# Weight staging buffers moved from a nine-slot rotating pool to one persistent arena tile indexed by a counter

A Trainium2 kernel in Tile, reviewed for correctness before it was run.

## The reference

~~~python
import jax
import jax.numpy as jnp
from jax import lax
import numpy as np
D_MODEL = 1024
BATCH = 1
SEQ = 256
DEPTH = 2
HEAD_DIM = 64
BLOCK = 128
NORM_EPS = 1e-6
FOX_HEADS = 4
FORGET_BIAS_MEAN = 2.0
SWA_Q_HEADS = 4
SWA_KV_HEADS = 2
SWA_GROUP = SWA_Q_HEADS // SWA_KV_HEADS
SWA_WINDOW = 128
MLA_HEADS = 4
MLA_Q_LORA = 256
MLA_KV_LORA = 128
MLA_NOPE_DIM = 64
MLA_ROPE_DIM = 32
MLA_V_DIM = 64
ROPE_THETA = 10000.0
DIL_HEADS = 4
DIL_PATTERNS = ((128, 1), (512, 4), (2048, 16))
MIX_WIDTH = (FOX_HEADS + SWA_Q_HEADS + DIL_HEADS) * HEAD_DIM + MLA_HEADS * MLA_V_DIM
IN_SIZES = (
    FOX_HEADS * HEAD_DIM, FOX_HEADS * HEAD_DIM, FOX_HEADS * HEAD_DIM, FOX_HEADS,
    SWA_Q_HEADS * HEAD_DIM, SWA_KV_HEADS * HEAD_DIM, SWA_KV_HEADS * HEAD_DIM,
    MLA_Q_LORA, MLA_KV_LORA, MLA_ROPE_DIM,
    DIL_HEADS * HEAD_DIM, DIL_HEADS * HEAD_DIM, DIL_HEADS * HEAD_DIM,
)
N_IN = sum(IN_SIZES)
FFN_DIM = 3584
N_EXPERTS = 8
TOP_K = 2
N_DENSE = (DEPTH + 1) // 2
N_MOE = DEPTH // 2
kernel_name = "hybrid_parallel_heads_fox_swa_mla_dilated_moe"
def rms_norm(x, g):
    xf = x.astype(jnp.float32)
    y = xf * lax.rsqrt(jnp.mean(xf * xf, axis=-1, keepdims=True) + NORM_EPS)
    return (y * g.astype(jnp.float32)).astype(x.dtype)
def to_heads(t, n_heads):
    B, S, _ = t.shape
    return t.reshape(B, S, n_heads, -1).transpose(0, 2, 1, 3)
def from_heads(t):
    B, H, S, d = t.shape
    return t.transpose(0, 2, 1, 3).reshape(B, S, H * d)
def alibi_slopes():
    n = SWA_Q_HEADS + DIL_HEADS
    return 2.0 ** (-8.0 * jnp.arange(1, n + 1, dtype=jnp.float32) / n)
def rope(t, positions):
    half = t.shape[-1] // 2
    inv_freq = ROPE_THETA ** (-jnp.arange(half, dtype=jnp.float32) / half)
    ang = positions[:, None, :, None].astype(jnp.float32) * inv_freq
    cos, sin = jnp.cos(ang), jnp.sin(ang)
    t1 = t[..., :half].astype(jnp.float32)
    t2 = t[..., half:].astype(jnp.float32)
    return jnp.concatenate([t1 * cos - t2 * sin, t2 * cos + t1 * sin], axis=-1).astype(t.dtype)
def causal_dense_attention(q, k, v, scale, log_decay=None):
    B, H, S, dq = q.shape
    nb = S // BLOCK
    key_pos = jnp.arange(S)
    xs = {"i": jnp.arange(nb), "q": jnp.moveaxis(q.reshape(B, H, nb, BLOCK, dq), 2, 0)}
    if log_decay is not None:
        xs["d"] = jnp.moveaxis(log_decay.reshape(B, H, nb, BLOCK), 2, 0)
    def one_block(blk):
        s = jnp.einsum("bhqd,bhkd->bhqk", blk["q"], k).astype(jnp.float32) * scale
        if "d" in blk:
            s = s + blk["d"][..., :, None] - log_decay[..., None, :]
        q_pos = blk["i"] * BLOCK + jnp.arange(BLOCK)
        s = jnp.where(key_pos[None, :] <= q_pos[:, None], s, -jnp.inf)
        p = jax.nn.softmax(s, axis=-1)
        return jnp.einsum("bhqk,bhkd->bhqd", p.astype(v.dtype), v)
    out = lax.map(one_block, xs)
    return jnp.moveaxis(out, 0, 2).reshape(B, H, S, v.shape[-1])
def banded_attention(q, k, v, span, slopes, dist_unit, scale):
    B, K, G, L, dh = q.shape
    dv = v.shape[-1]
    nb = -(-L // BLOCK)
    pad = nb * BLOCK - L
    q = jnp.pad(q, ((0, 0), (0, 0), (0, 0), (0, pad), (0, 0))).reshape(B, K, G, nb, BLOCK, dh)
    kv_pad = ((0, 0), (0, 0), (BLOCK, pad), (0, 0))
    k = jnp.pad(k, kv_pad).reshape(B, K, nb + 1, BLOCK, dh)
    v = jnp.pad(v, kv_pad).reshape(B, K, nb + 1, BLOCK, dv)
    k_band = jnp.concatenate([k[:, :, :-1], k[:, :, 1:]], axis=3)
    v_band = jnp.concatenate([v[:, :, :-1], v[:, :, 1:]], axis=3)
    s = jnp.einsum("bkgnqd,bknjd->bkgnqj", q, k_band).astype(jnp.float32) * scale
    dist = BLOCK + jnp.arange(BLOCK)[:, None] - jnp.arange(2 * BLOCK)[None, :]
    key_idx = (jnp.arange(nb)[:, None] - 1) * BLOCK + jnp.arange(2 * BLOCK)[None, :]
    valid = ((dist >= 0) & (dist <= span))[None] & (key_idx >= 0)[:, None, :]
    s = s - slopes.astype(jnp.float32)[None, :, :, None, None, None] * (dist * dist_unit).astype(jnp.float32)
    s = jnp.where(valid, s, -jnp.inf)
    m = jnp.max(s, axis=-1, keepdims=True)
    p = jnp.exp(s - m)
    l = jnp.sum(p, axis=-1, keepdims=True)
    o = jnp.einsum("bkgnqj,bknjd->bkgnqd", (p / l).astype(v.dtype), v_band)
    lse = (m + jnp.log(l))[..., 0]
    o = o.reshape(B, K, G, nb * BLOCK, dv)[:, :, :, :L]
    lse = lse.reshape(B, K, G, nb * BLOCK)[:, :, :, :L]
    return o, lse
def fox_mixer(q, k, v, f_logit, b_forget):
    qh, kh, vh = to_heads(q, FOX_HEADS), to_heads(k, FOX_HEADS), to_heads(v, FOX_HEADS)
    log_f = jax.nn.log_sigmoid(f_logit.astype(jnp.float32) + b_forget.astype(jnp.float32))
    cum = jnp.cumsum(jnp.transpose(log_f, (0, 2, 1)), axis=-1)
    return from_heads(causal_dense_attention(qh, kh, vh, HEAD_DIM ** -0.5, cum))
def swa_sink_mixer(q, k, v, sink, slopes):
    B, S, _ = q.shape
    qh = q.reshape(B, S, SWA_KV_HEADS, SWA_GROUP, HEAD_DIM).transpose(0, 2, 3, 1, 4)
    kh, vh = to_heads(k, SWA_KV_HEADS), to_heads(v, SWA_KV_HEADS)
    o, lse = banded_attention(qh, kh, vh, SWA_WINDOW - 1,
                              slopes.reshape(SWA_KV_HEADS, SWA_GROUP), 1, HEAD_DIM ** -0.5)
    sink = sink.astype(jnp.float32).reshape(SWA_KV_HEADS, SWA_GROUP)[None, :, :, None]
    o = o * jax.nn.sigmoid(lse - sink)[..., None].astype(o.dtype)
    return o.transpose(0, 3, 1, 2, 4).reshape(B, S, SWA_Q_HEADS * HEAD_DIM)
def mla_mixer(c_q, c_kv, k_rope, positions, q_norm, w_q_up, kv_norm, w_kv_up):
    B, S, _ = c_q.shape
    q = to_heads(rms_norm(c_q, q_norm) @ w_q_up, MLA_HEADS)
    kv = to_heads(rms_norm(c_kv, kv_norm) @ w_kv_up, MLA_HEADS)
    q = jnp.concatenate([q[..., :MLA_NOPE_DIM], rope(q[..., MLA_NOPE_DIM:], positions)], axis=-1)
    k_r = rope(k_rope[:, None], positions)
    k = jnp.concatenate([kv[..., :MLA_NOPE_DIM],
                         jnp.broadcast_to(k_r, (B, MLA_HEADS, S, MLA_ROPE_DIM))], axis=-1)
    o = causal_dense_attention(q, k, kv[..., MLA_NOPE_DIM:], (MLA_NOPE_DIM + MLA_ROPE_DIM) ** -0.5)
    return from_heads(o)
def by_residue(t, dil):
    B, H, S, d = t.shape
    return t.reshape(B, H, S // dil, dil, d).transpose(0, 1, 3, 2, 4).reshape(B, H * dil, S // dil, d)
def dilated_mixer(q, k, v, slopes):
    B, S, _ = q.shape
    qh, kh, vh = to_heads(q, DIL_HEADS), to_heads(k, DIL_HEADS), to_heads(v, DIL_HEADS)
    outs, lses = [], []
    for window, dil in DIL_PATTERNS:
        L = S // dil
        o, lse = banded_attention(by_residue(qh, dil)[:, :, None], by_residue(kh, dil), by_residue(vh, dil),
                                  window // dil, jnp.repeat(slopes, dil)[:, None], dil, HEAD_DIM ** -0.5)
        outs.append(o[:, :, 0].reshape(B, DIL_HEADS, dil, L, HEAD_DIM).transpose(0, 1, 3, 2, 4)
                    .reshape(B, DIL_HEADS, S, HEAD_DIM))
        lses.append(lse[:, :, 0].reshape(B, DIL_HEADS, dil, L).transpose(0, 1, 3, 2).reshape(B, DIL_HEADS, S))
    w = jax.nn.softmax(jnp.stack(lses), axis=0)
    o = jnp.sum(w[..., None].astype(qh.dtype) * jnp.stack(outs), axis=0)
    return from_heads(o)
def swiglu(t, w_gate, w_up, w_down):
    return (jax.nn.silu(t @ w_gate) * (t @ w_up)) @ w_down
def moe_swiglu(h, router, w_gate, w_up, w_down):
    B, S, D = h.shape
    t = h.reshape(B * S, D)
    logits = (t @ router).astype(jnp.float32)
    top_val, top_idx = lax.top_k(logits, TOP_K)
    gates = jax.nn.softmax(top_val, axis=-1)
    combine = jnp.sum(jax.nn.one_hot(top_idx, N_EXPERTS, dtype=jnp.float32) * gates[..., None], axis=1)
    out = jnp.zeros_like(t)
    for e in range(N_EXPERTS):
        out = out + combine[:, e:e + 1].astype(t.dtype) * swiglu(t, w_gate[e], w_up[e], w_down[e])
    return out.reshape(B, S, D)
def setup_inputs(seed: int = 0) -> dict:
    key = jax.random.key(seed)
    ks = jax.random.split(key, 24)
    f32 = jnp.float32
    def nrm(k, shape, fan_in):
        return jax.random.normal(k, shape, f32) * fan_in ** -0.5
    def gain(k, shape):
        return 1.0 + 0.02 * jax.random.normal(k, shape, f32)
    x = jax.random.normal(ks[0], (BATCH, SEQ, D_MODEL), f32)
    start = jax.random.randint(ks[1], (BATCH, 1), 0, 1024, dtype=jnp.int32)
    positions = start + jnp.arange(SEQ, dtype=jnp.int32)[None, :]
    return {
        "x": x,
        "positions": positions,
        "attn_norm": gain(ks[2], (DEPTH, D_MODEL)),
        "w_in": nrm(ks[3], (DEPTH, D_MODEL, N_IN), D_MODEL),
        "b_forget": FORGET_BIAS_MEAN + 0.1 * jax.random.normal(ks[4], (DEPTH, FOX_HEADS), f32),
        "mla_q_norm": gain(ks[5], (DEPTH, MLA_Q_LORA)),
        "w_q_up": nrm(ks[6], (DEPTH, MLA_Q_LORA, MLA_HEADS * (MLA_NOPE_DIM + MLA_ROPE_DIM)), MLA_Q_LORA),
        "mla_kv_norm": gain(ks[7], (DEPTH, MLA_KV_LORA)),
        "w_kv_up": nrm(ks[8], (DEPTH, MLA_KV_LORA, MLA_HEADS * (MLA_NOPE_DIM + MLA_V_DIM)), MLA_KV_LORA),
        "sinks": 0.5 * jax.random.normal(ks[9], (DEPTH, SWA_Q_HEADS), f32),
        "w_out": nrm(ks[10], (DEPTH, MIX_WIDTH, D_MODEL), MIX_WIDTH),
        "ffn_norm": gain(ks[11], (DEPTH, D_MODEL)),
        "dense_w_gate": nrm(ks[12], (N_DENSE, D_MODEL, FFN_DIM), D_MODEL),
        "dense_w_up": nrm(ks[13], (N_DENSE, D_MODEL, FFN_DIM), D_MODEL),
        "dense_w_down": nrm(ks[14], (N_DENSE, FFN_DIM, D_MODEL), FFN_DIM),
        "router": nrm(ks[15], (N_MOE, D_MODEL, N_EXPERTS), D_MODEL),
        "moe_w_gate": nrm(ks[16], (N_MOE, N_EXPERTS, D_MODEL, FFN_DIM), D_MODEL),
        "moe_w_up": nrm(ks[17], (N_MOE, N_EXPERTS, D_MODEL, FFN_DIM), D_MODEL),
        "moe_w_down": nrm(ks[18], (N_MOE, N_EXPERTS, FFN_DIM, D_MODEL), FFN_DIM),
        "final_norm": gain(ks[19], (D_MODEL,)),
    }
def reference(x, positions, attn_norm, w_in, b_forget, mla_q_norm, w_q_up, mla_kv_norm, w_kv_up, sinks,
              w_out, ffn_norm, dense_w_gate, dense_w_up, dense_w_down, router, moe_w_gate, moe_w_up,
              moe_w_down, final_norm):
    slopes = alibi_slopes()
    splits = np.cumsum(IN_SIZES)[:-1].tolist()
    for layer in range(DEPTH):
        h = rms_norm(x, attn_norm[layer])
        (fq, fk, fv, ff, sq, sk, sv, cq, ckv, kr, dq, dk, dv) = jnp.split(h @ w_in[layer], splits, axis=-1)
        y_a = fox_mixer(fq, fk, fv, ff, b_forget[layer])
        y_b = swa_sink_mixer(sq, sk, sv, sinks[layer], slopes[:SWA_Q_HEADS])
        y_c = mla_mixer(cq, ckv, kr, positions, mla_q_norm[layer], w_q_up[layer],
                        mla_kv_norm[layer], w_kv_up[layer])
        y_d = dilated_mixer(dq, dk, dv, slopes[SWA_Q_HEADS:])
        mixed = jnp.concatenate([y_a, y_b, y_c, y_d], axis=-1)
        x = x + mixed @ w_out[layer]
        h = rms_norm(x, ffn_norm[layer])
        j = layer // 2
        if layer % 2 == 0:
            x = x + swiglu(h, dense_w_gate[j], dense_w_up[j], dense_w_down[j])
        else:
            x = x + moe_swiglu(h, router[j], moe_w_gate[j], moe_w_up[j], moe_w_down[j])
    return rms_norm(x, final_norm)
_drawn_inputs = setup_inputs
def setup_inputs(seed=0):
    import zlib
    import numpy as np
    out = dict(_drawn_inputs(seed))
    spreads = {}
    factors = {'mla_q_norm': 8.0, 'mla_kv_norm': 4.32, 'final_norm': 2.839}
    for name, (base, spread) in spreads.items():
        noise = np.random.default_rng([zlib.crc32(name.encode()), seed]).standard_normal(out[name].shape)
        drawn = base * np.exp(spread * noise) if base else spread * noise
        out[name] = jnp.asarray(drawn.astype(out[name].dtype))
    for name, factor in factors.items():
        out[name] = (out[name] * factor).astype(out[name].dtype)
    return out
~~~

## The kernel before

This version passed the check below.

Parts that the change does not touch are left out, as marked.

~~~python
import math
from collections import deque
from contextlib import ExitStack
import numpy as np
import concourse.bass as bass
import concourse.tile as tile
from concourse import mybir
from concourse._compat import with_exitstack
F32 = mybir.dt.float32
F16 = mybir.dt.float16
BF16 = mybir.dt.bfloat16
I32 = mybir.dt.int32
U32 = mybir.dt.uint32
AF = mybir.ActivationFunctionType
OP = mybir.AluOpType
PSUM = bass.MemoryType.PSUM
P = 128
D = 1024
S = 256
NT = 2
KD = 8
DEPTH = 2
HD = 64
F = 3584
FC = 512
NCH = F // FC
NE = 8
EPS = 1e-6
N_IN = 2468
BIG = 1e30
SW = 512.0
SH = 16.0
N_STG = 9
SX = 64.0
N_CVT = 6
FQ, FK, FV, SQ, SK, MC, DQ, DK, DV = 0, 256, 512, 772, 1028, 1284, 1700, 1956, 2212
def host_constants():
    t = np.arange(P)
    d = (t[:, None] + P - np.arange(S)[None, :]).astype(np.float64)
    bias = np.zeros((P, 9, S))
    bias[:, 0] = np.where(d >= 0, 0.0, BIG)
    for i in range(4):
        bias[:, 1 + i] = np.where((d >= 0) & (d <= 127), 2.0 ** -(i + 1) * d, BIG)
        n = (d <= 128) * 1.0 + (d % 4 == 0) + (d % 16 == 0)
        ok = (d >= 0) & (n > 0)
        bias[:, 5 + i] = np.where(ok, 2.0 ** -(i + 5) * d - np.log(np.where(ok, n, 1.0)), BIG)
    ident = np.eye(P)
    tri = t[:, None] <= t[None, :]
    before = t[:, None] < t[None, :]
    iota = np.broadcast_to(t[None, :] + 1, (P, P))
    half = 16
    invf = np.float32(10000.0) ** (-np.arange(half, dtype=np.float32) / np.float32(half))
    c = np.concatenate(
        [ident, np.ones((P, P)), iota, np.broadcast_to(invf[None, :], (P, half)), tri, np.ones((P, P)), before], 1
    )
    return {"c_mat": c.astype(np.float32), "c_bias": bias.astype(np.float32)}
@with_exitstack
def hybrid_trunk_kernel(ctx: ExitStack, tc: tile.TileContext, a: dict, out: bass.AP, dbg=None):
    nc = tc.nc
    te, ve, se, ge = nc.tensor, nc.vector, nc.scalar, nc.gpsimd
    cst = ctx.enter_context(tc.tile_pool(name="cst", bufs=1))
    stgp = ctx.enter_context(tc.tile_pool(name="stgp", bufs=N_STG))
    cvtp = ctx.enter_context(tc.tile_pool(name="cvtp", bufs=N_CVT))
    com = ctx.enter_context(tc.tile_pool(name="com", bufs=1))
    ext = ctx.enter_context(tc.tile_pool(name="ext", bufs=1))
    psum = ctx.enter_context(tc.tile_pool(name="psum", bufs=1, space=PSUM))
    dram = ctx.enter_context(tc.tile_pool(name="dram", bufs=1, space=bass.MemoryType.DRAM))
    ctx.enter_context(tc.manual_schedule())
    banks = {"wk": [0, 1, 2, 3], "acc": [4, 5, 6, 7], "sc": [0, 1], "pt": [2], "o": [3]}
    turn = dict.fromkeys(banks, 0)
    def bank(kind, name):
        i = banks[kind][turn[kind] % len(banks[kind])]
        turn[kind] += 1
        return psum.tile([P, 512], F32, tag=f"b{i}", name=name)
    def rows(w, r0, kt, c0, n):
        return w[r0 : r0 + kt * P, c0 : c0 + n].rearrange("(k p) n -> p k n", p=P)
    def ffn_units(sets, by_cols=False, tail=False):
        got = []
        seq = [(s, c) for s in sets for c in range(NCH)]
        for i in range(len(seq) + 1):
            if i < len(seq):
                (wg, wu, _), c = seq[i]
                for w in (wg, wu):
                    if by_cols:
                        got += [(rows(w, 0, KD, c * FC + c0, 256), KD, 256) for c0 in (0, 256)]
                    else:
                        got += [(rows(w, r0, 4, c * FC, FC), 4, FC) for r0 in (0, 512)]
            if i > 0:
                (_, _, wd), c = seq[i - 1]
                if tail and i == len(seq):
                    got += [(rows(wd, c * FC + r0, kt, c0, 512), kt, 512) for r0, kt, c0 in ((0, 4, 0), (0, 2, 512), (256, 2, 512))]
                    break
                got += [(rows(wd, c * FC + r0, 2, 0, D), 2, D) for r0 in (0, 256)]
        return got
    MLA_KT = (2, 2, 4)
    units = []
    for layer in range(DEPTH):
        w = a["w_in"][layer]
        r0 = 0
        for kt in MLA_KT:
            units.append((rows(w, r0, kt, MC, 416), kt, 416))
            r0 += kt * P
        for c0, n in ((FV, 260), (FQ, 256), (FK, 256), (DQ, 256), (DK, 256), (DV, 256), (SQ, 256), (SK, 256)):
# ... lines 104 to 107 left out
        if layer % 2 == 0:
            sets = [(a["dense_w_gate"][j], a["dense_w_up"][j], a["dense_w_down"][j])]
        else:
            sets = [(a["moe_w_gate"][j, e], a["moe_w_up"][j, e], a["moe_w_down"][j, e]) for e in range(NE)]
        units += ffn_units(sets, layer % 2 == 0, layer == DEPTH - 1)
    class Stream:
# ... lines 114 to 121 left out
        def load_next(self, place=None):
            u = self.loaded
            if u < len(self.units):
                src, kt, n = self.units[u]
                stg = self.stage_tile(u, place)
                self.place[u] = place
                nc.sync.dma_start(stg[:, : kt * n].rearrange("p (k n) -> p k n", k=kt), src)
                self.stage[u] = stg
                self.loaded += 1
            elif place is None and self.last:
                self.last.pop()()
        def high_part(self, u, c):
            se.activation(self.high[u][:, c], self.stage[u][:, c], AF.Copy, scale=SW)
        def low_part(self, u, lo, c):
            ve.scalar_tensor_tensor(lo[:, c], self.stage[u][:, c], SW, self.high[u][:, c], op0=OP.mult, op1=OP.subtract)
        def split_next(self):
            u = self.split
            if u == len(self.units):
                return self.low_until(u)
            m = self.units[u][1] * self.units[u][2]
            self.high[u] = self.part_tiles[0](u)
            self.split += 1
            if u >= len(self.units) - self.brisk:
                self.low_until(u)
                lo = self.part_tiles[1](u)
                for c in (slice(0, m // 2), slice(m // 2, m)):
                    self.high_part(u, c)
                    self.low_part(u, lo, c)
                self.low_done(lo)
            else:
                self.high_part(u, slice(0, m))
                self.low_until(u)
        def top_up(self):
            if self.split < min(len(self.units), self.used + N_CVT):
                u = self.split
                self.high[u] = self.part_tiles[0](u)
                self.high_part(u, slice(0, self.units[u][1] * self.units[u][2]))
                self.split += 1
        def low_until(self, end):
            while self.low < end:
                lo = self.part_tiles[1](self.low)
                self.low_part(self.low, lo, slice(0, self.units[self.low][1] * self.units[self.low][2]))
                self.low_done(lo)
        def low_done(self, lo):
            u = self.low
            _, kt, n = self.units[u]
            self.stage.pop(u)
            self.ready[u] = tuple(z[:, : kt * n].rearrange("p (k n) -> p k n", k=kt) for z in (self.high.pop(u), lo))
            self.low += 1
            self.load_next(self.place.pop(u))
        def get(self, later=0):
            while self.split <= self.used + later:
                self.split_next()
            self.low_until(self.used + later + 1)
            return self.ready[self.used + later]
        def done(self):
            self.ready.pop(self.used)
            self.used += 1
            if self.later:
                return
            if self.used % 2 == 0 and self.used > 5:
                self.ahead = min(self.ahead + 1, self.most)
            self.go()
        def go(self):
            while not self.held and self.split < min(len(self.units), self.used + self.ahead):
                self.split_next()
            if self.split == len(self.units):
                self.low_until(self.split)
        def hold(self, on):
            self.held = on
            if on:
                self.low_until(self.split)
            else:
                self.go()
    parts = (
        lambda u: cvtp.tile([P, 2080], F16, tag="hi", name=f"hi{u}"),
        lambda u: cvtp.tile([P, 2080], F16, tag="lo", name=f"lo{u}"),
    )
    def stage_tile(u, place):
        if place:
            return (ext if place[0] == "e" else com).tile([P, 2048], F32, tag=place, name=f"stg{u}")
        return stgp.tile([P, 2080], F32, tag="stg", name=f"stg{u}")
    stream = [Stream(units, stage_tile, parts, N_CVT - 1)]
    stream[0].ahead = 3
    stream[0].brisk = 9
    def unit():
        return stream[0].get()
    def unit_done():
        stream[0].done()
    def hold(on):
        stream[0].hold(on)
    def spread(ap, n):
        return bass.AP(tensor=ap.tensor, offset=ap.offset, ap=[[0, P], [1, n]])
    def early_tile(layer):
        return ext.tile([P, 2048], F32, tag="e0", name=f"early_{layer}")
    def up_weights(layer, early, queue):
        wqn = early[:, 0:512].rearrange("p (k n) -> p k n", k=2)
        wqr = early[:, 512:768].rearrange("p (k n) -> p k n", k=2)
        wkn, wkv, mg = early[:, 768:1024], early[:, 1024:1280], early[:, 1280:1664]
        ge.dma_start(mg[:, 0:256], spread(a["mla_q_norm"][layer], 256))
        ge.dma_start(mg[:, 256:384], spread(a["mla_kv_norm"][layer], 128))
        for k in range(2):
            src = a["w_q_up"][layer][k * P : (k + 1) * P, :].rearrange("p (h c) -> p h c", h=4)
            queue.dma_start(wqn[:, k, :].rearrange("p (h c) -> p h c", h=4), src[:, :, 0:64])
            queue.dma_start(wqr[:, k, :].rearrange("p (h c) -> p h c", h=4), src[:, :, 64:96])
        src = a["w_kv_up"][layer].rearrange("p (h c) -> p h c", h=4)
        queue.dma_start(wkn.rearrange("p (h c) -> p h c", h=4), src[:, :, 0:64])
        queue.dma_start(wkv.rearrange("p (h c) -> p h c", h=4), src[:, :, 64:128])
        return wqn, wqr, wkn, wkv, mg, early[:, 1664:1920]
    first = ctx.enter_context(ExitStack())
    act0 = first.enter_context(tc.tile_pool(name="ph0", bufs=1))
    x = cst.tile([P, NT, D], F32, name="x")
    cm = cst.tile([P, 3 * P + 16], F32, name="cm")
    mid0 = ext.tile([P, 2048], F32, tag="e1", name="mid_0")
    gT = cst.tile([P, 4, KD], F32, name="gT")
    pos_i = cst.tile([P, NT], I32, name="pos_i")
    warm = com.tile([P, 2, KD, S], F16, tag="xn", name="warm")[:, 0, 0:2, :]
    ve.memset(warm, 0.0)
    nc.sync.dma_start(cm[:, 0:P], a["c_mat"][:, 0:P])
    nc.sync.dma_start(x[:, 0, 0:512], a["x"][0, 0:P, 0:512])
    with nc.allow_non_contiguous_dma("small vectors"):
        se.dma_start(gT[:, 0, :], a["attn_norm"][0].rearrange("(k p) -> p k", p=P))
        ge.dma_start(pos_i, a["positions"].rearrange("o (t p) -> p (o t)", p=P))
# ... lines 245 to 256 left out
    sink_bc = cst.tile([P, DEPTH, 4], F32, name="sink_bc")
    bf_bc = cst.tile([P, DEPTH, 4], F32, name="bf_bc")
# ... lines 259 to 263 left out
    bias = ext.tile([P, 9, S], F32, tag="e3", name="bias")
# ... lines 265 to 267 left out
    ups = up_weights(0, early0, nc.sync)
    for _ in range(N_STG - 8):
        stream[0].load_next()
    with nc.allow_non_contiguous_dma("small vectors"):
        for i, src in ((1, a["ffn_norm"][0]), (2, a["attn_norm"][1]), (3, a["ffn_norm"][1])):
            ge.dma_start(gT[:, i, :], src.rearrange("(k p) -> p k", p=P))
        rg = cst.tile([P, KD, NE], F32, name="rg")
# ... lines 275 to 278 left out
    cm16 = cst.tile([P, 4 * P], F16, name="cm16")
    ident16, tri16, before16, ones16 = cm16[:, 0:P], cm16[:, P : 3 * P], cm16[:, 3 * P : 4 * P], cm16[:, 2 * P : 3 * P]
    def rstd_of(ss, n, name, w):
        v, y, z = (com.tile([P, w], F32, tag=f"r{c}{w}", name=f"{c}_{name}", bufs=2) for c in "vyz")
# ... lines 283 to 289 left out
    def square_sums(name, both_on_act=False):
        ss = com.tile([P, NT], F32, tag="ss", name=f"ss_{name}")
        sq = com.tile([P, NT, D], F32, tag="xn", name=f"sq_{name}")
        for t in range(NT):
            if t == 0 or both_on_act:
                se.activation(sq[:, t, :], x[:, t, :], AF.Square, accum_out=ss[:, t : t + 1])
            else:
                ve.tensor_tensor_reduce(
                    sq[:, t, :], x[:, t, :], x[:, t, :], 1.0, 0.0, op0=OP.mult, op1=OP.add, accum_out=ss[:, t : t + 1]
                )
        return ss
    class Feed:
        def __init__(self, g, name):
            self.g, self.name = g, name
            both = com.tile([P, 2, KD, S], F16, tag="hx", name=f"hx_{name}")
            self.hh, self.hl = both[:, 0], both[:, 1]
            self.gs = com.tile([P, KD], F32, tag="gs", name=f"gs_{name}")
# ... lines 307 to 328 left out
        def scale(self, early=0):
# ... lines 330 to 333 left out
            rs = com.tile([P, NT], F32, tag="rs", name=f"rs_{self.name}")
# ... lines 335 to 341 left out
    class Plain:
        def __init__(self, gain):
            self.gain = gain
            self.xTf = com.tile([P, KD, S], F32, tag="hx", name="xTf")
            self.xg = com.tile([P, NT, D], F32, tag="xn", name="xg")
            self.ss = com.tile([P, 2, NT], F32, tag="ssm", name="ssm")
# ... lines 348 to 353 left out
        def turn(self, t, half):
# ... lines 355 to 359 left out
            if half == 0:
                se.copy(dst, src)
            else:
                ve.tensor_copy(dst, src)
        def logits(self, t):
# ... lines 365 to 371 left out
    cs = cst.tile([P, NT, 4, 16], F32, name="cs")
    def rope_angles(room):
        posf = com.tile([P, NT], F32, name="posf")
# ... lines 375 to 401 left out
    def attention(layer, act, feed, follow):
        def atile(shape, nm, dt=F32):
            return act.tile(shape, dt, tag=nm, name=f"{nm}_{layer}")
        wqn, wqr, wkn, wkv, mg, dgr = ups if layer == 0 else up_weights(layer, early_tile(layer), ge)
        mid = mid0 if layer == 0 else ext.tile([P, 2048], F32, tag="e1", name=f"mid_{layer}")
        late_t = ext.tile([P, 2048], F32, tag="e2", name=f"late_{layer}")
# ... lines 408 to 413 left out
        def alloc(g):
            slot = "A" if g == "B" else g
            if g == "C":
                qT[g], kT[g] = (mid[:, c0 : c0 + 512].rearrange("p (j s) -> p j s", j=2) for c0 in (1024, 1536))
            else:
                qT[g] = act.tile([P, 2, S], F32, tag=f"q{slot}", name=f"q{g}_{layer}")
                kT[g] = act.tile([P, 2, S], F32, tag=f"k{slot}", name=f"k{g}_{layer}")
            vv[g] = act.tile([P, NT, 256], F32, tag=f"v{slot}", name=f"v{g}_{layer}")
# ... lines 422 to 503 left out
        rtmp = act.tile([P, 128], F32, tag="o", name=f"rtmp_{layer}")
        late = {}
        def mla_b():
# ... lines 507 to 512 left out
            for j in range(3):
                ps, c0 = (p1, j * S) if j < 2 else (p2, 0)
                for t in range(NT):
                    te.transpose(ps[:, c0 + t * P : c0 + (t + 1) * P], cn[:, t, j * P : (j + 1) * P], ident)
# ... lines 517 to 547 left out
        QS = -(HD**-0.5)
# ... lines 549 to 565 left out
        for d, sc_ in ((qT, QS), (kT, 1.0)):
            stream[0].later = layer > 0 and d is qT
            for m in range(2):
                job_T("A", d, m, sc_)
                if m == 0 and d is qT:
                    mla_norm()
        def mla_a():
            rope(ge, kr[:, :, 0:1, :], c_sb[:, :, 384:416].rearrange("p t (h i) -> p t h i", h=1), 2, 1, rtmp[:, : NT * 16])
            ge.tensor_copy(kr[:, :, 1:4, :], kr[:, :, 0:1, :].to_broadcast([P, NT, 3, 32]))
        mixt = com.tile([P, 2, KD, S], F16, tag="xn", name=f"mix_{layer}")
# ... lines 576 to 598 left out
        def wo_job(g, t, ns=(0, 1), ks=(0, 1)):
# ... lines 600 to 604 left out
            for n in ns:
                for k in ks:
                    L = tuple(z[:, k0 + k, t * P : (t + 1) * P] for z in mix)
                    R = tuple(z[:, k, n * 512 : (n + 1) * 512] for z in w)
# ... lines 609 to 625 left out
        def qk(i):
# ... lines 627 to 630 left out
            q = qT[g][b0 : b0 + 64, m, :]
            k = kT[g][b0 : b0 + 64, (h % 2) ^ m if g == "B" else m, :]
            prods = [(q, k)]
            if g == "C":
                prods.append((late["qrT"][32 * h : 32 * h + 32, :], late["krT"][32 * h : 32 * h + 32, :]))
            for t in range(NT):
                nk = (t + 1) * P
                c0 = t * P
                n = len(prods)
                for j, (qq, kk) in enumerate(prods):
                    te.matmul(
                        ps[:, c0 : c0 + nk], qq[:, t * P : (t + 1) * P], kk[:, :nk], start=j == 0, stop=g != "A" and j == n - 1
                    )
                if g == "A":
                    for j in range(t + 1):
                        for zz in (lbh, lbl):
                            te.matmul(
                                ps[:, c0 + j * P : c0 + nk], zz[:, 4 * j + h, :], tri16[:, : nk - j * P], start=False,
                                stop=j == t and zz is lbl,
                            )
            bi = {"A": 0, "C": 0, "B": 1 + h, "D": 5 + h}[g]
            if h == 0:
                live["m", g] = act.tile([P, NT, 4], F32, tag="mn", name=f"mn{layer}_{i}", bufs=2)
                live["l", g] = act.tile([P, NT, 4], F32, tag="ll", name=f"ll{layer}_{i}", bufs=2)
# ... lines 655 to 670 left out
        def tr(i):
# ... lines 672 to 675 left out
            pT = act.tile([P, 384], F32, tag="pT", name=f"pT{layer}_{i}", bufs=2)
            se.copy(pT, ps[:, :384])
            live[i] = pT
        def pv(i):
# ... lines 680 to 683 left out
            ps = live["o"]
            vh = h // 2 if g == "B" else h
            vc = slice(vh * 64, (vh + 1) * 64)
            for t in range(NT):
# ... lines 688 to 702 left out
        def turn_out(g):
            o = live.pop(("ot", g)).rearrange("p a d -> p (a d)")
            ps = bank("acc" if g == "C" else "pt", f"ot{layer}{g}")
            for k in range(2):
                for t in range(NT):
# ... lines 708 to 712 left out
        NHD = len(heads)
        for i in range(NHD + 3):
# ... lines 715 to 722 left out
            if i == NHD + 1 and layer == DEPTH - 1:
                late["gain"] = act.tile([P, 3, 384], F32, tag="tt", name="gain").rearrange("p a s -> p (a s)")[:, :D]
                ge.dma_start(late["gain"], spread(a["ffn_norm"][layer], D))
            if i == NHD:
                if layer < DEPTH - 1:
                    hold(True)
                else:
                    stream[0].low_until(stream[0].split)
            fills.popleft()()
# ... lines 732 to 770 left out
    def ffn_stream(n_chunks, lhs, begin_acc, finish, hooks, tag, room, opening=None, closing=None):
        hTs, sgs = {}, {}
        def gate_up(g, is_up):
            ps = bank("wk", f"m{tag}{'u' if is_up else 'g'}{g}")
            begins = opening and g == 0 and not is_up
            if begins:
                opening(ps)
            for half in range(2):
                w = unit()
                for k in () if begins else range(4):
                    mm3(ps, lhs(g, half * 4 + k), tuple(z[:, k, :] for z in w), half == 0 and k == 0, half == 1 and k == 3)
                if half == 1:
                    if not is_up:
                        sgs[g] = room(FC, "sg", g, bool(tag), F32)
                        se.activation(sgs[g], ps, AF.Silu, scale=1.0 / SW)
                    else:
                        ve.scalar_tensor_tensor(sgs[g], ps, SH / SW, sgs[g], op0=OP.mult, op1=OP.mult)
                unit_done()
        def trans(g):
# ... lines 790 to 793 left out
            if closing and g == n_chunks - 1:
                both = room(2 * FC, "sg", g, False)
                hi, lo = both[:, :FC], both[:, FC:]
            else:
                hi, lo = (room(FC, f"hT{c}", g, bool(tag)) for c in "hl")
            se.copy(hi, ps)
            ve.tensor_tensor(lo, ps, hi, op=OP.subtract)
            hTs[g] = (hi, lo)
        def down(g):
            acc = begin_acc(g)
# ... lines 804 to 808 left out
            for half in range(2):
# ... lines 810 to 813 left out
                for n, k in pairs:
                    kk = half * 2 + k
                    L = tuple(z[:, kk * P : (kk + 1) * P] for z in hT)
                    R = tuple(z[:, k, n * 512 : (n + 1) * 512] for z in w)
# ... lines 818 to 835 left out
    def dense(layer, act, feed, follow):
        dg = act.tile([P, NT, P], F32, name="dg_d")
        rb = act.tile([P, S], F32, name="rb_d")
# ... lines 839 to 857 left out
        def products(ps, begins):
            w = unit()
            for c0, c1 in ((0, P), (P, S)) if begins else ((0, S),):
                for j in range(2):
                    for k in range(KD):
                        L = tuple(z[:, k, j * P : (j + 1) * P] for z in w)
                        R = tuple(z[:, c0:c1] for z in feed.k(k))
# ... lines 865 to 868 left out
        def leave_gate(g, m, ps):
            sg = act.tile([P, 512], F32, tag="sg", name=f"dsg{g}_{m}", bufs=4)
# ... lines 871 to 873 left out
        def leave_up(g, m, ps):
            sg = sgs.pop((g, m))
            u = act.tile([P, 512], F32, tag="du", name=f"du{g}_{m}", bufs=2)
            ve.scalar_tensor_tensor(pairs(u), pairs(ps), SH, rb2, op0=OP.mult, op1=OP.mult)
            ve.tensor_tensor(u, u, sg, op=OP.mult)
            hi = act.tile([P, 512], F16, tag="hTh", name=f"dhi{g}_{m}", bufs=4)
            lo = act.tile([P, 512], F16, tag="hTl", name=f"dlo{g}_{m}", bufs=4)
            se.copy(hi, u)
            ve.tensor_tensor(lo, u, hi, op=OP.subtract)
            hTs[g, m] = (hi, lo)
        def gate_up(g):
            pss = [bank("wk", f"dg{g}_{m}") for m in range(2)]
# ... lines 886 to 898 left out
        def down(g):
# ... lines 900 to 903 left out
            for half in range(2):
                w = unit()
                hT = hTs.pop((g, half))
                for t in range(NT):
                    for n in range(2):
                        for k in range(2):
                            L = tuple(z[:, k * S + t * P : k * S + (t + 1) * P] for z in hT)
                            R = tuple(z[:, k, n * 512 : (n + 1) * 512] for z in w)
# ... lines 912 to 932 left out
    def moe(layer, act, feed, follow):
        j = layer // 2
        xgf = feed.xg
        m8 = com.tile([P, NT, 8], F32, name="m8")
        ix = com.tile([P, NT, 8], U32, name="ix")
# ... lines 938 to 940 left out
            ve.max_index(ix[:, t, :], m8[:, t, :], lg)
        feed.turn(1, 1)
        top(0)
        pw = bank("acc", "warm_m")
        keep_warm(3, pw, ident16, cm16)
        feed.logits(1)
        stream[0].load_next("hx")
        ss = com.tile([P, NT], F32, tag="ss", name="ss_m")
        ve.tensor_tensor(ss, feed.ss[:, 0], feed.ss[:, 1], op=OP.add)
        y = rstd_of(ss, D, "m", NT)
        hh = act.tile([P, NT, D], F16, name="hh_m")
        hl = act.tile([P, NT, D], F16, name="hl_m")
        se.activation(hh[:, 0, :], xgf[:, 0, :], AF.Copy, scale=y[:, 0:1])
        top(1)
        ixf = com.tile([P, NT, 2], F32, name="ixf")
        g2 = com.tile([P, NT, 2], F32, name="g2")
        oh = com.tile([P, NT, 2, NE], F32, name="oh")
        mk16 = com.tile([P, NT, NE], F16, name="mk16")
        share = com.tile([P, 2, NT, NE], F32, name="share")
        pm, cb = share[:, 0], share[:, 1]
        ve.tensor_scalar(ixf, ix[:, :, 0:2], 1.0, None, op0=OP.add)
        ve.tensor_tensor(
            oh, iota1[:, None, None, :NE].to_broadcast([P, NT, 2, NE]), ixf[:, :, :, None].to_broadcast([P, NT, 2, NE]),
            op=OP.is_equal,
        )
        ve.tensor_tensor(mk16, oh[:, :, 0, :], oh[:, :, 1, :], op=OP.add)
        ve.tensor_scalar(hh[:, 1, :], xgf[:, 1, :], y[:, 1:2], None, op0=OP.mult)
        for t in range(NT):
            se.activation(xgf[:, t, :], xgf[:, t, :], AF.Copy, scale=y[:, t : t + 1])
            ge.tensor_tensor(hl[:, t, :], xgf[:, t, :], hh[:, t, :], op=OP.subtract)
        keep_warm(4, pw, ident16, cm16)
        psp = bank("acc", "pos")
        for t in range(NT):
            te.matmul(psp[:, t * NE : (t + 1) * NE], before16, mk16[:, t, :], start=True, stop=t == 0)
        te.matmul(psp[:, NE : 2 * NE], ones16, mk16[:, 0, :], start=False, stop=True)
        ve.scalar_tensor_tensor(pm, psp[:, : 2 * NE].rearrange("p (t e) -> p t e", t=NT), 1.0, mk16, op0=OP.add, op1=OP.mult)
        xg, pTs = {}, {}
        spare = {}
        def room(n, nm, e, own, dt=F16):
            if own:
                if nm not in spare:
                    pool, tag = (stgp, "stg") if dt is F32 else (cvtp, ("hi", "lo")[len(spare) % 2])
                    spare[nm] = pool.tile([P, 2080], dt, tag=tag, name=f"{nm}_own")
                return spare[nm][:, :n]
            tag = {"xgh": f"rh{e % 2}", "xgl": f"rl{e % 2}", "yh": f"rh{e % 2}", "yl": f"rl{e % 2}"}.get(nm, nm)
            return act.tile([P, n], dt, tag=tag, name=f"{nm}{e}", bufs=2 if nm in ("sg", "peT") else 1)
        def gather(e, parts, pos=None):
            own = pos is not None
            if "p" in parts:
                pe = room(S, "pe", e, own).rearrange("p (t n) -> p t n", t=NT)
                for t in range(NT):
                    pcol = pm[:, t, e : e + 1] if pos is None else pos[:, t : t + 1]
                    ve.tensor_scalar(pe[:, t, :], iota1, pcol, None, op0=OP.is_equal)
                xg[e] = pe
            if 0 in parts:
                xh, xl = (room(D, f"xg{c}", e, own).rearrange("p (k n) -> p k n", k=KD) for c in "hl")
                xg[e] = (xh, xl, xg[e])
            for i, src in ((0, hh), (1, hl)):
                if i not in parts:
                    continue
                dst, pe = xg[e][i], xg[e][2]
                for half in range(2):
                    ps = bank("wk", f"gx{e}_{i}{half}")
                    for q in range(4):
                        d = half * 4 + q
                        for t in range(NT):
                            te.matmul(ps[:, q * P : (q + 1) * P], src[:, t, d * P : (d + 1) * P], pe[:, t, :], start=t == 0, stop=t == 1)
                    dd = dst[:, half * 4 : half * 4 + 4, :]
                    if half == 0:
                        se.copy(dd, ps.rearrange("p (q s) -> p q s", q=4))
                    else:
                        ve.tensor_copy(dd, ps.rearrange("p (q s) -> p q s", q=4))
            if 1 in parts:
                ps = bank("wk", f"pet{e}")
                for t in range(NT):
                    te.matmul(ps[:, t * P : (t + 1) * P], pe[:, t, :], ident16, start=True, stop=True)
                pTs[e] = room(S, "peT", e, own)
                se.copy(pTs[e], ps[:, :S])
        keep_warm(2, pw, ident16, cm16)
        gather(0, ("p",))
        ve.tensor_tensor(g2[:, :, 1], m8[:, :, 1], m8[:, :, 0], op=OP.subtract)
        ve.tensor_tensor(g2[:, :, 1], g2[:, :, 1], y, op=OP.mult)
        se.activation(g2[:, :, 1], g2[:, :, 1], AF.Exp)
# ... lines 1024 to 1030 left out
        over = dram.tile([P, 2, NT, NE], F32, name="over")
        most_i = act.tile([1, 1], I32, name="most_i")
        def opening(ps):
            ws = [stream[0].get(i) for i in range(2)]
            for part in range(2):
# ... lines 1036 to 1038 left out
                for half in range(2):
                    for k in range(4):
                        L = xg[0][part][:, half * 4 + k, :]
                        for z in ws[half][: 2 - part]:
                            te.matmul(ps, L, z[:, k, :], start=part + half + k == 0 and z is ws[0][0], stop=part == 1 and half == 1 and k == 3)
            shares()
            turn["wk"] += 1
# ... lines 1046 to 1053 left out
        def count():
            ps = bank("wk", "cnt")
            for t in range(NT):
                te.matmul(ps[:1, :NE], ones16[:, 0:1], mk16[:, t, :], start=t == 0, stop=t == 1)
            most = act.tile([1, 1], F32, name="most")
            ve.tensor_reduce(most, ps[:1, :NE], axis=mybir.AxisListType.X, op=OP.max)
            ve.tensor_copy(most_i, most)
            ge.dma_start(over, share)
        accs, ys = {}, {}
        def begin(g):
            e = g // NCH
            if e not in accs:
                accs[e] = [bank("acc", f"ey{e}_{i}") for i in range(2)]
            return accs[e]
        def finish(g, n, ps):
            e = g // NCH
            if n == 0:
                ys[e] = tuple(room(D, f"y{c}", e, e == NE) for c in "hl")
            yh, yl = ys[e]
            c = slice(n * 512, (n + 1) * 512)
            se.activation(yh[:, c], ps, AF.Copy, scale=1.0 / SW)
            ve.scalar_tensor_tensor(yl[:, c], ps, 1.0 / SW, yh[:, c], op0=OP.mult, op1=OP.subtract)
        def scatter(e, t, n, comb=None):
            ccol = cb[:, t, e : e + 1] if comb is None else comb[:, t : t + 1]
            ps = bank("wk", f"st{e}_{t}{n}")
            for i in range(2):
                te.matmul(ps, pTs[e][:, t * P : (t + 1) * P], ys[e][i][:, n * 512 : (n + 1) * 512], start=i == 0, stop=i == 1)
            xs = x[:, t, n * 512 : (n + 1) * 512]
            ve.scalar_tensor_tensor(xs, ps, ccol, xs, op0=OP.mult, op1=OP.add)
        def hooks(g):
            e, c = divmod(g, NCH)
            if g == 0:
                count()
            if g >= 44:
                stream[0].most = max(stream[0].most - 1, 3)
                stream[0].ahead = stream[0].most
            if c in (1, 2) and e > 0:
                for n in range(2):
                    scatter(e - 1, c - 1, n)
            if c in (2, 3, 4) and e + 1 < NE:
                gather(e + 1, ({2: "p", 3: 0, 4: 1}[c],))
        fin = {}
        def final_gain():
            fin["g"] = stgp.tile([P, 2080], F32, tag="stg", name="final_gain")[:, :D]
            nc.sync.dma_start(fin["g"], spread(a["final_norm"], D))
        stream[0].last.append(final_gain)
        def open_fin(tag):
            fin["o"] = com.tile([P, NT, D], F32, tag="xn", name=f"o_{tag}")
            fin["sq"] = com.tile([P, NT, D], F32, tag="hx", name=f"sq_{tag}")
            fin["ss"] = act.tile([P, 2, NT], F32, tag="ssf", name=f"ssf_{tag}")
        def leave(n, add=True):
            c = slice(n * 512, (n + 1) * 512)
            o, sq, ssf = fin["o"], fin["sq"], fin["ss"]
            for t in range(NT):
                if add:
                    scatter(NE - 1, t, n)
                se.activation(sq[:, t, c], x[:, t, c], AF.Square, accum_out=ssf[:, n, t : t + 1])
                if n == 0:
                    ge.tensor_tensor(o[:, t, c], x[:, t, c], fin["g"][:, c], op=OP.mult)
        def close_fin(tag):
            o = fin["o"]
            ss = act.tile([P, NT], F32, tag="ss_fin", name=f"ss_{tag}")
            ve.tensor_tensor(ss, fin["ss"][:, 0], fin["ss"][:, 1], op=OP.add)
            y = rstd_of(ss, D, tag, NT)
            for t in range(NT):
                for n in range(2):
                    c = slice(n * 512, (n + 1) * 512)
                    if n == 0:
                        se.activation(o[:, t, c], o[:, t, c], AF.Copy, scale=y[:, t : t + 1])
                    else:
                        ve.scalar_tensor_tensor(o[:, t, c], x[:, t, c], y[:, t : t + 1], fin["g"][:, c], op0=OP.mult, op1=OP.mult)
                    nc.sync.dma_start(out[0, t * P : (t + 1) * P, c], o[:, t, c])
        def spill(e):
            pc = act.tile([P, 2, NT], F32, tag="pc", name="pc")
            with nc.allow_non_contiguous_dma("small vectors"):
                nc.sync.dma_start(pc, over[:, :, :, bass.ds(e, 1)].rearrange("p i t o -> p i (t o)"))
            ve.tensor_scalar(pc[:, 0, :], pc[:, 0, :], float(P), None, op0=OP.subtract)
            sets = [tuple(a[n][j, bass.ds(e, 1)].rearrange("o k n -> (o k) n") for n in ("moe_w_gate", "moe_w_up", "moe_w_down"))]
            halves = {}
            def part(i, u):
                if i == 0:
                    halves[u] = com.tile([P, 2, 2048], F16, tag="xn", name=f"vp{u}")
                return halves[u][:, i]
            main, stream[0] = stream[0], Stream(
                ffn_units(sets), lambda u, _: com.tile([P, 2048], F32, tag="hx", name=f"vs{u}"), (lambda u: part(0, u), lambda u: part(1, u)), 0
# ... lines 1139 to 1150 left out
        def closing(g, hT, acc):
            open_fin("main")
            for i, (n, kks) in enumerate(((0, range(4)), (1, (0, 1)), (1, (2, 3)))):
                w = unit()
                for k, kk in enumerate(kks):
                    L = tuple(z[:, kk * P : (kk + 1) * P] for z in hT)
# ... lines 1157 to 1178 left out
    def dump(i):
        if dbg is not None:
            for t in range(NT):
                nc.sync.dma_start(dbg[i, t * P : (t + 1) * P, :], x[:, t, :])
# ... lines 1183 to 1194 left out
    for i, (phase, layer) in enumerate(((attention, 0), (dense, 0), (attention, 1), (moe, 1))):
        with first if i == 0 else tc.tile_pool(name=f"ph{i}", bufs=1) as act:
            feed = phase(layer, act0 if i == 0 else act, feed, follows[i])
        dump(i)
_INS = [
# ... lines 1200 to 1202 left out
def kernel(**inputs):
# ... lines 1204 to 1209 left out
    for name, v in feed.items():
        arrays[f"in_{name}_dram"] = v
        args[name] = nc.dram_tensor(f"in_{name}_dram", v.shape, mybir.dt.from_np(v.dtype), kind="ExternalInput").ap()
    out = nc.dram_tensor("out_0_dram", (1, S, D), F32, kind="ExternalOutput").ap()
# ... lines 1214 to 1218 left out
~~~

## The change

The nine rotating staging tiles for streamed fp32 weights become one tile, `arena`, of shape `[P, N_STG, 2080]`, and a Python counter hands out its slices in rotation. Loads and the high/low splits are then ordered by access dependencies on slices of one long-lived tile, with no tile allocation and release per weight unit. The two late users of the old pool, the spill path's fp32 `sg` buffer and the final norm gain, take fixed slices 0 and 1 of the arena. SBUF use stays the same.

~~~diff
--- before.py
+++ after.py
@@ -58,9 +58,11 @@
 def hybrid_trunk_kernel(ctx: ExitStack, tc: tile.TileContext, a: dict, out: bass.AP, dbg=None):
     nc = tc.nc
     te, ve, se, ge = nc.tensor, nc.vector, nc.scalar, nc.gpsimd
     cst = ctx.enter_context(tc.tile_pool(name="cst", bufs=1))
-    stgp = ctx.enter_context(tc.tile_pool(name="stgp", bufs=N_STG))
+    stgp = ctx.enter_context(tc.tile_pool(name="stgp", bufs=1))
+    arena = stgp.tile([P, N_STG, 2080], F32, name="arena")
+    slot = [0]
     cvtp = ctx.enter_context(tc.tile_pool(name="cvtp", bufs=N_CVT))
     com = ctx.enter_context(tc.tile_pool(name="com", bufs=1))
     ext = ctx.enter_context(tc.tile_pool(name="ext", bufs=1))
     psum = ctx.enter_context(tc.tile_pool(name="psum", bufs=1, space=PSUM))
@@ -199,9 +201,10 @@
     )
     def stage_tile(u, place):
         if place:
             return (ext if place[0] == "e" else com).tile([P, 2048], F32, tag=place, name=f"stg{u}")
-        return stgp.tile([P, 2080], F32, tag="stg", name=f"stg{u}")
+        slot[0] += 1
+        return arena[:, slot[0] % N_STG, :]
     stream = [Stream(units, stage_tile, parts, N_CVT - 1)]
     stream[0].ahead = 3
     stream[0].brisk = 9
     def unit():
@@ -978,9 +981,12 @@
         spare = {}
         def room(n, nm, e, own, dt=F16):
             if own:
                 if nm not in spare:
-                    pool, tag = (stgp, "stg") if dt is F32 else (cvtp, ("hi", "lo")[len(spare) % 2])
+                    pool, tag = (cvtp, "hi") if dt is F32 else (cvtp, ("hi", "lo")[len(spare) % 2])
+                    if dt is F32:
+                        spare[nm] = arena[:, 0, :]
+                        return spare[nm][:, :n]
                     spare[nm] = pool.tile([P, 2080], dt, tag=tag, name=f"{nm}_own")
                 return spare[nm][:, :n]
             tag = {"xgh": f"rh{e % 2}", "xgl": f"rl{e % 2}", "yh": f"rh{e % 2}", "yl": f"rl{e % 2}"}.get(nm, nm)
             return act.tile([P, n], dt, tag=tag, name=f"{nm}{e}", bufs=2 if nm in ("sg", "peT") else 1)
@@ -1093,9 +1099,9 @@
             if c in (2, 3, 4) and e + 1 < NE:
                 gather(e + 1, ({2: "p", 3: 0, 4: 1}[c],))
         fin = {}
         def final_gain():
-            fin["g"] = stgp.tile([P, 2080], F32, tag="stg", name="final_gain")[:, :D]
+            fin["g"] = arena[:, 1, :D]
             nc.sync.dma_start(fin["g"], spread(a["final_norm"], D))
         stream[0].last.append(final_gain)
         def open_fin(tag):
             fin["o"] = com.tile([P, NT, D], F32, tag="xn", name=f"o_{tag}")
~~~

## The check

The check is the build for the chip, then a run in the instruction-level simulator with its race detector on. The run must end, and the outputs must be finite and agree with the reference within bounds. The ways it can end:

A. it passes
B. a data race: two accesses to the same memory (SBUF, PSUM or DRAM) that nothing orders, a PSUM bank conflict among them
C. a semaphore race: a wait that different increments can meet, or an increment or clear that is not ordered with a wait and can change what the wait sees
D. deadlock or hang: instructions wait on each other for ever, whether the build finds the cycle, the simulator stops, or the run times out
E. NaN or inf turns up in an output or on the way
F. wrong values: finite, but they differ from the reference by more than the check allows
G. a read of memory that was never written or still holds another tile's data, or an access out of bounds
H. the build refuses the kernel: no space, an operand or instruction that the hardware rules do not allow, or a check of the builder such as low-precision accumulation
I. the chip stops the program with an error

## The review, before the run

**Rotation of ordinary loads.** The writer is `nc.sync.dma_start(stg[...], src)`. The readers are `high_part` on the scalar engine and `low_part` on the vector engine. Once the nine slices have been filled, a new load into the arena is issued only from `low_done`, after both reads of unit u have been traced, and it inherits u's place through `self.load_next(self.place.pop(u))`. Units retire in order, so the oldest unplaced unit is always the one freed. With at most nine unplaced units live, which the old pool also required, `slot[0] % N_STG` lands on that freed slice. The overlap of slices gives Tile the WAR edges to both readers and the RAW edges to the new ones. This is safe.

**Placed loads.** Units with a place (`"hx"`, `"e…"`) do not advance `slot`. They keep their own chain and do not disturb the rotation.

**Space and shapes.** 9 × 2080 × 4 = 74,880 bytes per partition, as before. `arena[:, i, :]` is a `[P, 2080]` view, and slicing or rearranging a view is already done elsewhere (`warm`, `early`). No refusal by the build is visible.

**Spill buffer.** `spare[nm] = arena[:, 0, :]` is reached only with `own` true and dtype F32. That is the spill path, which replaces `stream[0]` with a stream staging in `com`. The main stream has finished with slice 0 by then, and the gain is in slice 1. The tuple `(cvtp, "hi")` for F32 is unused. This is safe.

**Final gain, the doubtful place.** `fin["g"] = arena[:, 1, :D]` is written by `final_gain`. That function runs from `load_next` under `elif place is None and self.last`, at the first unplaced `low_done` after the last unit has been *loaded*. It does not wait for the last unit to be consumed. One arena slice has just been freed at that moment. The other eight still hold weights whose `low_part`, and mostly whose `high_part`, has yet to be traced. The old `stgp.tile(..., tag="stg")` could receive only a released slot. The new code names slice 1 whatever is in it.

The first unplaced unit takes slice 1 and the ninth takes slice 0. After N unplaced units the freed slice is (N+1) mod 9, so slice 1 is right only when N is a multiple of 9.

Units per attention layer are 3 + 8, plus 4 for `w_out` (inferred from `wo_job`, since those lines are hidden). The dense FFN has 7 × 6 = 42. The MoE has 56 × 6 + 1 = 337, because the tail splits the last down projection into three. The total is 15 + 42 + 15 + 337 = 409, which is 4 mod 9. The number of placed units would have to be 4 mod 9 as well.

With the `"hx"` chain alone, one unit in ten is placed, starting near unit 85. That gives about 33 placed units and N = 376, which is 7 mod 9. The freed slice would be 8, while slice 1 would hold a live unit of expert 7. Hidden `"e…"` places change the count, but nothing in the code ties it to a multiple of 9.

**How that would show.** Tile orders conflicting accesses in program order. The gain DMA waits for the earlier load and any earlier read, and the later `low_part` waits for the gain DMA. The overwrite is fully ordered, so the race detector has nothing to report. The memory is initialised and belongs to one tile, so no stale or unwritten read is refused.

The first 1024 columns of one weight unit become the broadcast gain, about 2.84 where weights are about 0.03 (gate/up) or 0.017 (down). Scaled by `SW` = 512 this is about 1,450, well inside fp16, so both split parts stay finite. If the high part was already taken, `low = gain*512 - high` still rebuilds the gain. One late unit of expert 7 is then wrong by two orders of magnitude, and every token routed to that expert leaves the bounds. The gain itself stays correct, because no later load reuses slice 1.

**Deadlock and semaphores.** All new edges run backwards in program order, and no manual semaphores are involved. PSUM code is untouched.

Least trust: `fin["g"] = arena[:, 1, :D]`.

A 0.11, B 0.04, C 0.01, D 0.02, E 0.01, F 0.77, G 0.02, H 0.02, I 0.00

Forecast: F

## The result

The version gave wrong values.

~~~text
output 0 (1, 256, 1024): relative error 5.361e-01 (under 2e-2 is asked for); farthest at (0, 231, 413): 0.6548599004745483 for -11.341267585754395
~~~

## The repair

A later version passed the same check. Against the failing version:

~~~diff
--- before.py
+++ after.py
@@ -55,19 +55,19 @@
     )
     return {"c_mat": c.astype(np.float32), "c_bias": bias.astype(np.float32)}
 @with_exitstack
 def hybrid_trunk_kernel(ctx: ExitStack, tc: tile.TileContext, a: dict, out: bass.AP, dbg=None):
     nc = tc.nc
     te, ve, se, ge = nc.tensor, nc.vector, nc.scalar, nc.gpsimd
     cst = ctx.enter_context(tc.tile_pool(name="cst", bufs=1))
     stgp = ctx.enter_context(tc.tile_pool(name="stgp", bufs=1))
     arena = stgp.tile([P, N_STG, 2080], F32, name="arena")
-    slot = [0]
+    free, held = list(range(N_STG)), {}
     cvtp = ctx.enter_context(tc.tile_pool(name="cvtp", bufs=N_CVT))
     com = ctx.enter_context(tc.tile_pool(name="com", bufs=1))
     ext = ctx.enter_context(tc.tile_pool(name="ext", bufs=1))
     psum = ctx.enter_context(tc.tile_pool(name="psum", bufs=1, space=PSUM))
     dram = ctx.enter_context(tc.tile_pool(name="dram", bufs=1, space=bass.MemoryType.DRAM))
     ctx.enter_context(tc.manual_schedule())
     banks = {"wk": [0, 1, 2, 3], "acc": [4, 5, 6, 7], "sc": [0, 1], "pt": [2], "o": [3]}
     turn = dict.fromkeys(banks, 0)
     def bank(kind, name):
@@ -162,18 +162,20 @@
         def low_until(self, end):
             while self.low < end:
                 lo = self.part_tiles[1](self.low)
                 self.low_part(self.low, lo, slice(0, self.units[self.low][1] * self.units[self.low][2]))
                 self.low_done(lo)
         def low_done(self, lo):
             u = self.low
             _, kt, n = self.units[u]
             self.stage.pop(u)
+            if u in held and self is stream[0]:
+                free.append(held.pop(u))
             self.ready[u] = tuple(z[:, : kt * n].rearrange("p (k n) -> p k n", k=kt) for z in (self.high.pop(u), lo))
             self.low += 1
             self.load_next(self.place.pop(u))
         def get(self, later=0):
             while self.split <= self.used + later:
                 self.split_next()
             self.low_until(self.used + later + 1)
             return self.ready[self.used + later]
         def done(self):
@@ -196,20 +198,20 @@
             else:
                 self.go()
     parts = (
         lambda u: cvtp.tile([P, 2080], F16, tag="hi", name=f"hi{u}"),
         lambda u: cvtp.tile([P, 2080], F16, tag="lo", name=f"lo{u}"),
     )
     def stage_tile(u, place):
         if place:
             return (ext if place[0] == "e" else com).tile([P, 2048], F32, tag=place, name=f"stg{u}")
-        slot[0] += 1
-        return arena[:, slot[0] % N_STG, :]
+        held[u] = free.pop(0)
+        return arena[:, held[u], :]
     stream = [Stream(units, stage_tile, parts, N_CVT - 1)]
     stream[0].ahead = 3
     stream[0].brisk = 9
     def unit():
         return stream[0].get()
     def unit_done():
         stream[0].done()
     def hold(on):
         stream[0].hold(on)
@@ -1094,19 +1096,19 @@
                 stream[0].most = max(stream[0].most - 1, 3)
                 stream[0].ahead = stream[0].most
             if c in (1, 2) and e > 0:
                 for n in range(2):
                     scatter(e - 1, c - 1, n)
             if c in (2, 3, 4) and e + 1 < NE:
                 gather(e + 1, ({2: "p", 3: 0, 4: 1}[c],))
         fin = {}
         def final_gain():
-            fin["g"] = arena[:, 1, :D]
+            fin["g"] = arena[:, free.pop(0), :D]
             nc.sync.dma_start(fin["g"], spread(a["final_norm"], D))
         stream[0].last.append(final_gain)
         def open_fin(tag):
             fin["o"] = com.tile([P, NT, D], F32, tag="xn", name=f"o_{tag}")
             fin["sq"] = com.tile([P, NT, D], F32, tag="hx", name=f"sq_{tag}")
             fin["ss"] = act.tile([P, 2, NT], F32, tag="ssf", name=f"ssf_{tag}")
         def leave(n, add=True):
             c = slice(n * 512, (n + 1) * 512)
             o, sq, ssf = fin["o"], fin["sq"], fin["ss"]
~~~

## Which parts matter

Each of these was run through the same check:

- the repair without its part at lines 171 to 171 (from `self.ready[u] = tuple(z[:, : kt * n].rearrange("p (k n) -> p k n", k=k`) of the failing version: was refused by the build ("IndexError: pop from empty list /   line 166, in low_until: self.low_done(lo) /   line 173, in low_done: self.load_next(self.place.pop(u))")
- the repair without its part at lines 1103 to 1103 (from `fin["g"] = arena[:, 1, :D]`) of the failing version: gave wrong values, as before

## Why

**The fault.** `final_gain` in the failing version runs

`fin["g"] = arena[:, 1, :D]`
`nc.sync.dma_start(fin["g"], spread(a["final_norm"], D))`

It is called from `load_next`, under `elif place is None and self.last`. That branch is reached when `self.loaded` has hit `len(self.units)` and an unplaced unit has just been retired by `low_done`. All weights are loaded by then, but the last of them are not yet split. Those without a place still sit in the arena as fp32.

In the version before, `stgp.tile([P, 2080], F32, tag="stg", name="final_gain")` could only get a slot whose earlier tile had been released. The arena has no such allocation, and the constant 1 takes the place of "a slot that is free".

**The arithmetic.** `slot[0]` is raised before use, so the unplaced units take slices 1, 2, …, 8, 0, 1, and so on. Units retire in order, so the slices come free in the same order. After N unplaced loads the next slice in turn is (N+1) mod 9. With only that slice free, index 1 is right only when N is a multiple of 9. Nothing in the code shown ties N to 9.

The gain DMA therefore replaces the first 1024 columns of a weight unit that has still to be split. The later `high_part` and `low_part` read the gain as weights. If the high part was already taken, `low_part` brings the sum back to the gain anyway.

The scaled values fit fp16, so the result is finite. Every access is to one tile and is ordered as the code is written, so the only complaint is about values: relative error 5.361e-01, with 0.6548599004745483 for -11.341267585754395 at the farthest element.

**The repair.** The decisive line is `fin["g"] = arena[:, free.pop(0), :D]`. It takes a slice that `low_done` has handed back. The repair without this line, with all its bookkeeping kept, gave wrong values as before. The line cures the fault and does not merely silence the check.

The lines `held[u] = free.pop(0)` and `free.append(held.pop(u))` supply the list. Without the append the build stopped with "IndexError: pop from empty list", because slices were taken and never returned. That shows what the new scheme needs, not a second fault in the old counter.

The counter looks sound. The list is first in, first out and is refilled in unit order, so it gives the same rotation, shifted by one. The repaired kernel never found the list empty, so the next slice in turn was always free. A counter version with only the gain's slice corrected is not run. The smallest such change would be `arena[:, (slot[0] + 1) % N_STG, :D]`, not run. It would also have to be kept off slice 0, which the spill path uses.

The repair leaves `spare[nm] = arena[:, 0, :]` as it was. By the same rotation the repaired gain would land in slice 0 only when N is a multiple of 9, the case in which the failing version would have been right. So the two do not meet for this unit list. That is an argument from the code, not a run.

**Not settled.** N depends on placed loads and on `w_out` units, partly in lines left out. Which unit was overwritten, and whether it was a gate, up or down piece, is not shown. An error confined to tokens routed to one late expert would suit the size of the message, but no run isolates it. Nor is it shown whether the spill path ran.

## On a chip

Yes, the same harm would be done on a chip: the gain DMA lands on weights before they are split, and the matmuls then use the gain values. Ordering by semaphores does not help, since the order itself is the wrong one. This rests on the code and the simulator's values; no chip run is shown.

## The review in hindsight

The review named the cause and the letter. The deciding step was to ask when `final_gain` runs, not only where it writes: "It does not wait for the last unit to be consumed." Next to that stood "The new code names slice 1 whatever is in it." It then saw why the race detector would be silent, since every access is ordered within one tile, and why the values stay finite. That separated F from B, E and G.

The unit count is softer than its figures look. The 409 includes an inferred four per layer for `w_out`, and N = 376 and "The freed slice would be 8" rest on one assumed chain of placed loads. "One late unit of expert 7 is then wrong" is likewise not confirmed by any run. The forecast did not need these: it was enough that nothing in the code shown ties N to a multiple of 9, and the review says so.

Clearing the rotation itself was right in effect. The repair's list hands out slices in the same cyclic order and never ran empty in the passing version.

## What to carry to other kernels

When a rotating pool is replaced by one long-lived tile with hand-picked slices, the check that a slot is free goes with the pool. List every former allocation and show for each which slice is free at that point in the code, above all for the odd users outside the rotation. A constant index into slices that are still in rotation needs a count modulo the number of slices. An overwrite inside one tile is ordered by the dependency tracking, so here only the comparison with the reference caught it.
